# A change to a kernel

A Trainium2 kernel in raw Bass. Each change is traced through the code before it is run; then its result is given, and at the end why.

## The inputs

From the reference program:

~~~python
D_MODEL = 1024
BATCH = 1
SEQ = 512
DEPTH = 1
HEAD_DIM = 64
HEADS_PER_GROUP = 4
DILATED_GROUPS = ((128, 1), (512, 4), (2048, 16))
N_GROUPS = len(DILATED_GROUPS)
N_ATTN_HEADS = N_GROUPS * HEADS_PER_GROUP
ATTN_WIDTH = N_ATTN_HEADS * HEAD_DIM
ATTN_OUT_WIDTH = HEADS_PER_GROUP * HEAD_DIM
ROT_DIM = HEAD_DIM // 4
ROPE_THETA = 500000.0
BLOCK = 128
POOL_WINDOWS = (2, 4, 8, 16)
POOL_GROUP_WIDTH = 128
POOL_WIDTH = len(POOL_WINDOWS) * POOL_GROUP_WIDTH
N_BRANCHES = 2
IN_WIDTH = 3 * ATTN_WIDTH + POOL_WIDTH + N_BRANCHES * D_MODEL
D_FF = 2816
RMS_EPS = 1e-6
DEPTH_2 = 2
N_A_LAYERS = DEPTH_2 // 2
N_B_LAYERS = DEPTH_2 - N_A_LAYERS
RET_HEADS = 4
RET_QK_DIM = 256
RET_V_DIM = 512
RET_WIDTH = RET_HEADS * RET_V_DIM
RET_QK_WIDTH = RET_HEADS * RET_QK_DIM
RET_CHUNK = 128
ROPE_BASE = 10000.0
SB_HEADS = 8
SB_QK_DIM = 128
SB_V_DIM = 256
SB_QK_WIDTH = SB_HEADS * SB_QK_DIM
SB_WIDTH = SB_HEADS * SB_V_DIM
SB_BLOCK = 128
EPS = 1e-6
_drawn_inputs = setup_inputs
def setup_inputs(seed=0):
    out = dict(first_inputs(seed))
    for name, value in second_inputs(seed + 1).items():
        if name != "x":
            out[name + "_2"] = value
    return out
def setup_inputs(seed=0):
    import zlib
    import numpy as np
    out = dict(_drawn_inputs(seed))
    spreads = {}
    factors = {'ffn1_norm': 3.145,
     'mix_norm': 2.907,
     'pool_scale': 3.282,
     'ffn2_norm': 4.103,
     'ret_norm_post_2': 3.319,
     'kv_norm_2': 4.507,
     'sb_norm_pre_2': 4.259,
     'sb_norm_post_2': 4.973}
    for name, (base, spread) in spreads.items():
        noise = np.random.default_rng([zlib.crc32(name.encode()), seed]).standard_normal(out[name].shape)
        drawn = base * np.exp(spread * noise) if base else spread * noise
        out[name] = __import__('jax').numpy.asarray(drawn.astype(out[name].dtype))
    for name, factor in factors.items():
        out[name] = (out[name] * factor).astype(out[name].dtype)
    return out
~~~

## The kernel

This version passes the check below. Parts that the changes do not touch are left out, as marked.

~~~python
from contextlib import ExitStack, contextmanager
import numpy as np
import concourse.bass as bass
from concourse import mybir
F32 = mybir.dt.float32
F32R = mybir.dt.float32r
ALU = mybir.AluOpType
ACT = mybir.ActivationFunctionType
AX_X = mybir.AxisListType.X
P = 128
TOK = 512
D = 1024
DC = D // P
# ... lines 14 to 16 left out
SLAB = 16 * BLK
RING = 2
BANKS = 4
EPS = 1e-6
# ... lines 21 to 24 left out
KEYS = TOK + 2 * P
POOL_WINDOWS = (2, 4, 8, 16)
PAD = max(POOL_WINDOWS)
RET_HEADS, RET_KC, RET_VC = 4, 2, 4
SB_HEADS, SB_VC = 8, 2
TB = TOK // P
TRI = [TOK - P * m for m in range(TB)]
TRI_AT = [sum(TRI[:m]) for m in range(TB)]
# ... lines 33 to 35 left out
GAINS = ["ffn1_norm", "mix_norm", "ffn2_norm", "final_norm", "ret_norm_pre_2", "ret_norm_post_2",
         "kv_norm_2", "sb_norm_pre_2", "sb_norm_post_2"]
class Count:
    def __init__(self):
        self.k, self.turn, self.per = 0, None, 0
    def at(self, extra=0):
        return self.k + extra if self.turn is None else self.turn * self.per + (self.k + extra)
    def landed(self):
        first = 16 * (self.k // RING + 1)
        return first if self.turn is None else self.turn * (16 * self.per // RING) + first
    def next(self, by=1):
        self.k += by
        return self.at()
# ... lines 49 to 58 left out
def block_kernel(nc, dram, out):
    with ExitStack() as ctx:
        def sb(name, shape, dt=F32, scope=ctx):
            return scope.enter_context(nc.sbuf_tensor(name, shape, dt))
        def sem(name):
            return ctx.enter_context(nc.semaphore(name))
# ... lines 65 to 68 left out
        x_hi = sb("x_hi", [P, DC, TOK], F32R)
        x_lo = sb("x_lo", [P, DC, TOK], F32R)
        tmp = sb("tmp", [P, 6 * TOK])
        ssq = sb("ssq", [P, TOK])
        rstd = sb("rstd", [P, TOK])
        gains = sb("gains", [P, len(GAINS), DC])
        pool_scale = sb("pool_scale", [P, len(POOL_WINDOWS)])
        ident = sb("ident", [P, P])
# ... lines 77 to 93 stand in the diff
            pool_hi = sb("pool_hi", [P, 4, TOK], F32R, scope)
            pool_lo = sb("pool_lo", [P, 4, TOK], F32R, scope)
            with ExitStack() as inner:
                qk_hi = sb("qk_hi", [P, 2, N_GROUPS, TOK], F32R, inner)
                qk_lo = sb("qk_lo", [P, 2, N_GROUPS, TOK], F32R, inner)
                va_hi = sb("va_hi", [P, TB, N_GROUPS, 256], F32R, inner)
# ... lines 100 to 112 left out
        with ExitStack() as scope:
            y_ret = sb("y_ret", [P, DC, TOK], F32, scope)
# ... lines 115 to 124 left out
        with ExitStack() as scope:
            y_sb = sb("y_sb", [P, DC, TOK], F32, scope)
            kv_hi = sb("kv_hi", [P, DC, TOK], F32R, scope)
            kv_lo = sb("kv_lo", [P, DC, TOK], F32R, scope)
            skq_hi = sb("skq_hi", [P, 2, TOK], F32R, scope)
            skq_lo = sb("skq_lo", [P, 2, TOK], F32R, scope)
            sv_hi = sb("sv_hi", [P, TB, 256], F32R, scope)
            sv_lo = sb("sv_lo", [P, TB, 256], F32R, scope)
            sp_hi = sb("sp_hi", [P, TRI_COLS], F32R, scope)
            sp_lo = sb("sp_lo", [P, TRI_COLS], F32R, scope)
            s_gate = sb("s_gate", [P, SB_VC, TOK], F32, scope)
            so_hi = sb("so_hi", [P, SB_VC, TOK], F32R, scope)
            so_lo = sb("so_lo", [P, SB_VC, TOK], F32R, scope)
        acc = ctx.enter_context(nc.psum_tensor("acc", [P, BANKS, TOK], F32))
# ... lines 139 to 145 stand in the diff
        const_ready = sem("const_ready")
        w_hi_ready = sem("w_hi_ready")
        w_ready = sem("w_ready")
        seg_done = sem("seg_done")
        acc_free = sem("acc_free")
        att_full = sem("att_full")
        att_free = sem("att_free")
        fn_ready = sem("fn_ready")
        prob_ready = sem("prob_ready")
        turned = sem("turned")
        stage_ready = sem("stage_ready")
        mixed = sem("mixed")
# ... lines 158 to 163 stand in the diff
        block = ctx.enter_context(nc.Block())
        @block.sync
        def _(sp):
            n = Count()
            def fetch(src, cols=SLAB):
                sp.wait_ge(w_ready, n.at(1))
                slot = n.k % RING
                sp.dma_start(raw[:, slot, 0:cols], src).then_inc(raw_landed[slot], 16)
                n.next()
            def ffn(name):
                with loop(sp, FC // 2, (n, 2)) as i:
                    for j in range(2):
                        fetch(dram[name + "_up"][2 * i + j])
                with loop(sp, DC, (n, 2)) as i:
# ... lines 178 to 184 stand in the diff
            for i in range(2):
                fetch(dram["mix_pool"][i])
            for g in range(N_GROUPS):
                fetch(dram["mix_v"][g])
            fetch(dram["pool_w"], 4 * BLK)
# ... lines 190 to 202 left out
            with loop(sp, RET_HEADS - 1, (n, 8)) as i:
                for j in range(2, 6):
                    fetch(dram["ret_head"][i, j])
                for j in range(2):
                    fetch(dram["ret_head"][i + 1, j])
                for j in range(2):
                    fetch(dram["ret_out"][i, j])
            for j in range(2, 6):
# ... lines 211 to 218 stand in the diff
            with loop(sp, SB_HEADS // 2 - 1, (n, 8)) as i:
                for j in range(2):
                    fetch(dram["sb_g"][2 * i + (j + 1)])
                    fetch(dram["sb_out"][2 * i + j])
                    fetch(dram["sb_kq"][2 * i + (j + 2)])
# ... lines 224 to 227 left out
            for c in range(DC):
                sp.wait_ge(h_ready, c + 1)
                sp.dma_start(out[:, c, :], h[:, c, :]).then_inc(out_landed, 16)
            sp.wait_ge(out_landed, 16 * DC)
        FFN_SEGS = FC * 2 + DC * 2
        MIX_SEGS = 3 * 2 + 3 * 2 + 2 * 2 + 4 + 3 * 2 + DC * 4 + DC
        @block.gpsimd
# ... lines 235 to 241 stand in the diff
            pool.wait_ge(seg_done, 2 * FFN_SEGS + MIX_SEGS)
            for dst, name in ((rope_b, "rope_b"), (decay, "decay")):
                pool.dma_start(dst[:], dram[name]).then_inc(ret_landed, 16)
        @block.scalar
        def _(act):
            n, s, u, b = Count(), Count(), Count(), Count()
            val, turn = Count(), Count()
            def prep():
                slot = n.k % RING
                act.wait_ge(raw_landed[slot], n.landed())
                if s.k:
                    act.wait_ge(seg_done, s.at())
                nc.scalar.activation(w_hi[:, slot, :], raw[:, slot, :], ACT.Copy).then_inc(w_hi_ready, 1)
                n.next()
            def split_val(dst, src):
                act.wait_ge(val_ready, val.next())
                nc.scalar.activation(dst, src, ACT.Copy).then_inc(hi_ready, 1)
# ... lines 259 to 268 stand in the diff
                    split_val(dst[:, c, :], t(c % 4))
            def ffn():
                norm(x_hi)
                with loop(act, FC // 2, (n, 2), (s, 4), (u, 4)) as i:
                    for j in range(2):
                        prep()
                        act.wait_ge(seg_done, s.at(1))
                        nc.scalar.activation(t(j), acc[:, u.k % BANKS, :], ACT.Silu).then_inc(fn_ready, 1)
                        act.wait_ge(acc_free, u.at(BANKS + 2))
                        nc.scalar.activation(g_hi[:, 2 * i + j, :], t(2 + j), ACT.Copy).then_inc(hi_ready, 1)
                        s.next(2)
                        u.next(2)
                with loop(act, DC // 4, (n, 8), (s, 8), (u, 4)):
                    for j in range(8):
# ... lines 283 to 290 stand in the diff
                split_acc(stage_hi[:, o * TOK:(o + 1) * TOK], acc[:, u.k % BANKS, :], 1)
                s.next()
                u.next()
            def rope_done(g, o):
                b.next()
# ... lines 296 to 306 left out
            def attend(a):
                def exps(k):
# ... lines 309 to 311 left out
                    nc.scalar.activation(tmp[:, at:at + KEYS], tmp[:, at:at + KEYS], ACT.Exp,
                                         bias=neg_max[:, k:k + 1],
# ... lines 314 to 353 left out
            with loop(act, DC // 4, (n, 6), (s, 16), (u, 16), (val, 4)) as i:
                for j in range(2):
# ... lines 356 to 358 left out
                    for k in range(2):
                        prep()
                        for o in range(2):
                            act.wait_ge(seg_done, s.next())
                            nc.scalar.activation(t(4 + o), acc[:, u.k % BANKS, :], ACT.Sigmoid).then_inc(fn_ready, 1)
                            u.next()
                        split_val(m_hi[:, 4 * i + (2 * j + k), :], t(2 * k))
            with loop(act, DC // 4, (n, 2), (s, 4), (u, 4)):
                for j in range(2):
                    prep()
# ... lines 369 to 376 stand in the diff
            def ret_rope(o):
                prep()
                rope_split_b(o)
                s.next(2)
# ... lines 381 to 388 left out
            def gate(dst):
                prep()
                for o in range(2):
                    act.wait_ge(acc_free, u.next() + BANKS)
                    nc.scalar.activation(dst[:, o, :], dst[:, o, :], ACT.Silu).then_inc(fn_ready, 1)
# ... lines 394 to 421 left out
                    u.next(4)
            for o in range(2):
                ret_rope(o)
            with loop(act, RET_HEADS - 1, (n, 8), (s, 20), (u, 20), (b, RET_BANKS), (val, 2 * RET_KC + RET_VC)):
# ... lines 426 to 435 stand in the diff
                    split_acc(skq_hi[:, o, :], acc[:, u.k % BANKS, :], 1)
                    s.next()
                    u.next()
            def sb_v():
                prep()
                for o in range(2):
                    split_acc(sv_hi[:, 2 * o:2 * o + 2, :],
                              acc[:, u.k % BANKS, :].rearrange("p (k c) -> p k c", k=2), 1)
                    s.next()
                    u.next()
            z, e = tmp[:, 0:TRI_COLS], tmp[:, TRI_COLS:2 * TRI_COLS]
            def sb_soft():
                b.next(TB)
                act.wait_ge(val_ready, val.next())
                nc.scalar.activation(e, e, ACT.Exp).then_inc(act_step, 1)
                act.wait_ge(act_step, step.next())
                nc.scalar.activation(e, e, ACT.Ln, bias=1.0).then_inc(fn_ready, 1)
# ... lines 453 to 462 left out
            def sb_body(first, last):
# ... lines 464 to 468 left out
                for o in range(2):
                    act.wait_ge(acc_free, u.next() + BANKS)
                    nc.scalar.activation(s_gate[:, o, :], s_gate[:, o, :], ACT.Silu).then_inc(fn_ready, 1)
# ... lines 472 to 475 left out
                if not last:
                    sb_kq()
                sb_gated()
                if not last:
# ... lines 480 to 497 stand in the diff
                slot = n.k % RING
                dve.wait_ge(w_hi_ready, n.at(1))
                tt(w_lo[:, slot, :], raw[:, slot, :], w_hi[:, slot, :].bitcast(F32), ALU.subtract).then_inc(w_ready, 1)
                n.next()
            def link(ins):
                ins.then_inc(dve_step, 1)
                dve.wait_ge(dve_step, step.next())
            def low(dst, src, hi_part, done=op_ready):
                dve.wait_ge(hi_ready, hi.next())
                tt(dst, src, hi_part.bitcast(F32), ALU.subtract).then_inc(done, 1)
                if done is op_ready:
# ... lines 509 to 535 stand in the diff
                        dve.wait_ge(fn_ready, fn.next())
                        dve.wait_ge(seg_done, s.next(2))
# ... lines 538 to 543 stand in the diff
                    for j in range(4):
                        prep()
                        prep()
                        dve.wait_ge(seg_done, s.next(2))
# ... lines 548 to 566 stand in the diff
                settle()
                low(stage_lo[:, cols], acc[:, u.k % BANKS, :], stage_hi[:, cols])
                tt(t(o), acc[:, u.k % BANKS, :], rope_a[:, 0, :], ALU.mult).then_inc(acc_free, 1)
                s.next()
                u.next()
            def rope_done(g, o, split_after):
                dve.wait_ge(att_full, b.next())
                tt(t(2 + o), att[:, (b.k - 1) % BANKS, :], rope_a[:, 1, :], ALU.mult).then_inc(att_free, 1)
                dve.wait_ge(att_free, b.at(BANKS))
                dve.wait_ge(acc_free, u.at(BANKS - split_after))
                tt(t(o), t(o), t(2 + o), ALU.add).then_inc(val_ready, 1)
# ... lines 578 to 588 left out
            def attend(a):
# ... lines 590 to 599 left out
                def stage(k):
                    at, bank = KEYS * (k % 2), u.k + 2 * k
# ... lines 602 to 613 left out
                for k in range(UNITS):
                    if k + 2 < UNITS:
                        scores(k + 2)
                    done = step.at()
# ... lines 618 to 629 left out
            for i, window in enumerate(POOL_WINDOWS):
# ... lines 631 to 641 left out
                src, reach = rows[0], 1
                while reach < window:
                    dst = rows[2] if src is rows[1] else rows[1]
                    link(tt(dst[:, PAD:], src[:, PAD:], src[:, PAD - reach:width - reach], ALU.add))
                    src, reach = dst, 2 * reach
# ... lines 647 to 669 left out
            with loop(dve, DC // 4, (n, 6), (s, 16), (u, 16), (fn, 8), (hi, 4), (op, 4)) as i:
                for j in range(2):
# ... lines 672 to 678 left out
                    for k in range(2):
                        prep()
                        s.next(2)
                        for o in range(2):
                            dve.wait_ge(fn_ready, fn.next())
                            tt(t(2 * k + o), t(4 + o), t(2 * k + o), ALU.mult).then_inc(acc_free, 1)
                            u.next()
                        dve.wait_ge(acc_free, u.at(BANKS))
                        tt(t(2 * k), t(2 * k), t(2 * k + 1), ALU.add).then_inc(val_ready, 1)
                        low(m_lo[:, 4 * i + (2 * j + k), :], t(2 * k), m_hi[:, 4 * i + (2 * j + k), :])
            nc.vector.memset(ssq[:], 0.0).then_inc(ssq_ready, 1)
            sq.next()
            with loop(dve, DC // 4, (n, 2), (s, 4), (u, 4), (step, 4), (sq, 4)) as i:
                for j in range(2):
                    prep()
                    for o in range(2):
                        c = 4 * i + (2 * j + o)
                        dve.wait_ge(seg_done, s.next())
# ... lines 697 to 708 stand in the diff
                settle()
                x1, x2 = acc[:, u.k % BANKS, :], acc[:, (u.k + 1) % BANKS, :]
                u.next(2)
                cos, sin = rope_b[:, 0, :], rope_b[:, 1, :]
                tt(t(0), x1, cos, ALU.mult)
                tt(t(1), x2, sin, ALU.mult)
                tt(t(2), x1, sin, ALU.mult)
                tt(t(3), x2, cos, ALU.mult).then_inc(acc_free, 2)
            def rope_sums(o, since=0):
                dve.wait_ge(acc_free, u.at(BANKS - since))
                tt(t(0), t(0), t(1), ALU.subtract).then_inc(val_ready, 1)
                tt(t(2), t(2), t(3), ALU.add).then_inc(val_ready, 1)
# ... lines 721 to 740 left out
            def ret_body(head, last):
# ... lines 742 to 762 left out
                for c in range(RET_VC):
                    ins = tt(r_out[:, c, :], r_out[:, c, :], att[:, (b.k - 1) % BANKS, :], ALU.subtract)
# ... lines 765 to 770 left out
                for c in range(RET_VC):
                    dve.wait_ge(fn_ready, fn.next())
                    ins = tt(r_out[:, c, :], r_out[:, c, :], r_gate[:, c, :], ALU.mult)
# ... lines 774 to 778 left out
                dve.wait_ge(dve_step, gated)
                for c in range(RET_VC):
                    tt(r_out[:, c, :], r_out[:, c, :], rstd[:], ALU.mult).then_inc(val_ready, 1)
# ... lines 782 to 788 left out
                    rope_sums(1)
                for j in range(2):
                    prep()
                    for o in range(4):
                        c = 4 * j + o
# ... lines 794 to 799 stand in the diff
            with loop(dve, RET_HEADS - 1, (n, 8), (s, 20), (u, 20), (b, RET_BANKS), (fn, RET_VC + 1),
                      (hi, 4 + TB + RET_VC + 2 * RET_KC), (step, 2 + 3 + 1), (sq, RET_VC),
# ... lines 802 to 830 stand in the diff
                for o in range(2):
                    low(skq_lo[:, o, :], acc[:, u.k % BANKS, :], skq_hi[:, o, :], acc_free)
                    s.next()
                    u.next()
            def sb_v():
                prep()
                for o in range(2):
                    low(sv_lo[:, 2 * o:2 * o + 2, :], acc[:, u.k % BANKS, :].rearrange("p (k c) -> p k c", k=2),
                        sv_hi[:, 2 * o:2 * o + 2, :], acc_free)
                    s.next()
                    u.next()
            def sb_out(first, last):
                for c in range(first, last):
                    dve.wait_ge(seg_done, s.next())
                    tt(y_sb[:, c, :], acc[:, u.k % BANKS, :], y_sb[:, c, :], ALU.add).then_inc(acc_free, 1)
                    u.next()
# ... lines 847 to 852 left out
            def sb_body(first, last):
                prep()
                settle()
                for m in range(TB):
                    at, bank = TRI_AT[m], b.k % BANKS
# ... lines 858 to 875 left out
                for m in range(TB):
                    zm = z[:, TRI_AT[m]:TRI_AT[m] + TRI[m]]
                    dve.wait_ge(att_full, b.next())
                    tt(zm, zm, att[:, (b.k - 1) % BANKS, 0:TRI[m]], ALU.subtract).then_inc(att_free, 1)
# ... lines 880 to 882 left out
                for d in range(SB_VC):
                    dve.wait_ge(att_full, b.next())
                    dve.wait_ge(fn_ready, fn.next())
                    tt(s_gate[:, d, :], s_gate[:, d, :], att[:, (b.k - 1) % BANKS, :], ALU.mult).then_inc(att_free, 1)
                for d in range(SB_VC):
                    low(so_lo[:, d, :], s_gate[:, d, :], so_hi[:, d, :])
# ... lines 889 to 903 stand in the diff
            op, sq, prob = Count(), Count(), Count()
            staged = Count()
            mm = nc.tensor.matmul
            def slab():
                pe.wait_ge(w_ready, n.at(RING + 1))
                slot = n.k % RING
                n.next()
                return lambda i, width=BLK: (w_hi[:, slot, i * width:(i + 1) * width],
                                             w_lo[:, slot, i * width:(i + 1) * width])
            def bank():
                pe.wait_ge(acc_free, u.at(1))
                u.next()
                return acc[:, (u.k - 1) % BANKS, :]
            def side_bank():
                pe.wait_ge(att_free, b.at(1))
                b.next()
                return att[:, (b.k - 1) % BANKS, :]
            def passes(dst, still, move, first, last):
                mm(dst, still[0], move[0], start=first, stop=False)
                mm(dst, still[0], move[1], start=False, stop=False)
                return mm(dst, still[1], move[0], start=False, stop=last)
            def project(w, first_block, x, chunks=DC, wait=None):
                dst = bank()
                for c in range(chunks):
                    if wait is not None:
                        pe.wait_ge(op_ready, op.at(wait - op.k + c + 1))
                    last = passes(dst, w(first_block + c), (x[0][:, c, :], x[1][:, c, :]), c == 0, c == chunks - 1)
                last.then_inc(seg_done, 1)
            def values(x, blocks):
                w = slab()
                for k in range(TB):
                    if k % 2 == 0:
                        dst = bank()
                    for c in range(DC):
                        last = passes(dst[:, 256 * (k % 2):256 * (k % 2) + 256],
                                      (x[0][:, c, blocks[k]], x[1][:, c, blocks[k]]), w(c, 256), c == 0, c == DC - 1)
                    if k % 2:
                        last.then_inc(seg_done, 1)
            def mean_square(skip=0, mean=mean_d):
                pe.wait_ge(ssq_ready, sq.at())
                dst = side_bank()
                b.next(skip)
                mm(dst, mean[:], ssq[:], start=True, stop=True).then_inc(att_full, 1 + skip)
            x = (x_hi, x_lo)
            def pair(wait=None):
                w = slab()
                dst = bank(), bank()
                for c in range(DC):
                    if wait is not None:
                        pe.wait_ge(op_ready, wait + c + 1)
                    for o in range(2):
                        last = passes(dst[o], w(o * DC + c), (x[0][:, c, :], x[1][:, c, :]), c == 0, c == DC - 1)
                        if c == DC - 1:
                            last.then_inc(seg_done, 1)
            def ffn(adds):
                sq.next(adds)
                mean_square()
                at = op.k
                op.next(DC)
                with loop(pe, FC // 2, (n, 2), (u, 4), (op, 2)):
                    for j in range(2):
                        pair(at if j == 0 else None)
                    op.next(2)
                with loop(pe, DC // 4, (n, 8), (u, 4)):
                    for j in range(4):
                        dst = bank()
                        for half in range(2):
                            w = slab()
                            k0 = half * FC // 2
                            if j == 0:
                                pe.wait_ge(op_ready, op.at(k0 + FC // 2 - FC))
                            for k in range(FC // 2):
                                last = passes(dst, w(k), (g_hi[:, k0 + k, :], g_lo[:, k0 + k, :]),
                                              k0 + k == 0, k0 + k == FC - 1)
                            last.then_inc(seg_done, 1)
            pe.wait_ge(const_ready, 1)
            ffn(DC)
            plain = [slice(P * k, P * k + P) for k in range(TB)]
# ... lines 982 to 984 left out
            normed = op.k
# ... lines 986 to 1008 left out
            def attend(a):
# ... lines 1010 to 1028 left out
                first = u.k
# ... lines 1030 to 1086 left out
            op.next(DC)
            with loop(pe, DC // 4, (n, 2), (u, 4)):
                for j in range(2):
                    w = slab()
                    project(w, 0, (m_hi, m_lo), wait=at if j == 0 else None)
# ... lines 1092 to 1102 stand in the diff
                for m in range(TB):
                    dst = side_bank()
                    for c in range(RET_KC):
                        ins = passes(dst[:, 0:TRI[m]], (rqk_hi[:, 1, c, plain[m]], rqk_lo[:, 1, c, plain[m]]),
                                     (rqk_hi[:, 0, c, P * m:], rqk_lo[:, 0, c, P * m:]), c == 0, c == RET_KC - 1)
                    ins.then_inc(att_full, 1)
# ... lines 1109 to 1111 left out
                pe.wait_ge(op_ready, op.at())
                pe.wait_ge(acc_free, u.at(BANKS - 2))
                for c in range(RET_VC):
                    dst = side_bank()
                    for m in range(TB):
                        cols = slice(TRI_AT[m], TRI_AT[m] + TRI[m])
                        ins = passes(dst[:, P * m:], (rv_hi[:, m, P * c:P * c + P], rv_lo[:, m, P * c:P * c + P]),
                                     (rs_hi[:, cols], rs_lo[:, cols]), m == 0, m == TB - 1)
                    ins.then_inc(att_full, 1)
                pair()
                pe.wait_ge(op_ready, op.next())
                mm(side_bank(), mean_v[:], t(4), start=True, stop=True).then_inc(att_full, 1)
# ... lines 1124 to 1129 left out
                normed = op.k
                op.next(RET_VC)
                if not last:
                    op.next(2 * RET_KC)
                for j in range(2):
                    w = slab()
# ... lines 1136 to 1153 stand in the diff
                project(w, 0, kv)
                project(w, DC, x)
            def sb_out():
                pe.wait_ge(op_ready, op.at())
                w = slab()
# ... lines 1159 to 1165 stand in the diff
                pair()
                if not first:
                    sb_out()
                pe.wait_ge(op_ready, op.next())
                for m in range(TB):
                    dst = side_bank()
                    for k in range(m, TB):
# ... lines 1173 to 1175 left out
                        ins = mm(dst[:, P * (k - m):TRI[m]], still[:], sp_lo[:, cols], start=False, stop=k == TB - 1)
                    ins.then_inc(att_full, 1)
                if not last:
                    sb_kq()
                pe.wait_ge(op_ready, op.next())
                pe.wait_ge(acc_free, u.at(BANKS - 2 - (0 if first else DC) - (0 if last else 2)))
                for d in range(SB_VC):
                    dst = side_bank()
                    for m in range(TB):
                        cols = slice(TRI_AT[m], TRI_AT[m] + TRI[m])
                        ins = passes(dst[:, P * m:], (sv_hi[:, m, P * d:P * d + P], sv_lo[:, m, P * d:P * d + P]),
                                     (sp_hi[:, cols], sp_lo[:, cols]), m == 0, m == TB - 1)
                    ins.then_inc(att_full, 1)
# ... lines 1189 to 1196 stand in the diff
                    sb_body(False, False)
            sb_body(False, True)
            sb_out()
            sq.next(DC)
            mean_square()
# ... lines 1202 to 1206 left out
def lay_out(a):
# ... lines 1208 to 1241 left out
    kv, sbi, sbo = a["w_kv_2"], a["sb_w_in_2"][0], tiles(a["sb_w_out_2"][0])
# ... lines 1243 to 1251 left out
def constants():
# ... lines 1253 to 1277 left out
    first = np.arange(1, PAD + 1, dtype=f)
# ... lines 1279 to 1287 left out
def kernel(**inputs):
# ... lines 1289 to 1293 left out
    arrays, dram = {}, {}
    for name, a in laid.items():
        a = np.ascontiguousarray(a)
        arrays[f"in_{name}"] = a
        dram[name] = nc.dram_tensor(f"in_{name}", a.shape, mybir.dt.from_np(a.dtype), kind="ExternalInput").ap()
# ... lines 1299 to 1302 left out
~~~

## The check

Each version is built for the chip and then run in the instruction-level simulator with its race detector on. The run must end, and the outputs must be finite and agree with the reference within bounds. A version can fail by a data race, a semaphore race, a deadlock, NaN or inf, wrong values, a read of memory that it has not written, or a refusal by the build. The simulator fills memory that was never written with NaN and refuses most reads of bytes that still belong to an earlier tile. The race detector takes semaphore waits and drains, with what follows from them, as order. Queue order serves between TensorE's matmuls and transposes, except in the row-tile case below; on another engine it does not order a compute instruction's write after an earlier compute instruction's read, whatever the distance. It also counts as data races, when nothing orders them, two engines on one PSUM bank and 32-partition quadrant, reads included; two matmuls from different row tiles of one tiling mode into one bank and quadrant; and two Pool instructions in which different Q7 cores both read or both write the same 16 partitions, the cores being counted from each operand's start partition. A wait on an engine's compute instruction covers its earlier compute instructions. Most reads of SBUF or PSUM bytes last written under another tensor's name are refused, padding included.

## Change 1, to the kernel above

~~~diff
--- before.py
+++ after.py
@@ -77,17 +77,22 @@
         mean_d = sb("mean_d", [P, P])
         mean_v = sb("mean_v", [P, P])
         diag_neg = sb("diag_neg", [P, P])
-        signs = sb("signs", [P, 3, P])
         rot_r = sb("rot_r", [P, P], F32R)
         tri_r = sb("tri_r", [P, P], F32R)
         ones_r = sb("ones_r", [P, P], F32R)
         eps = sb("eps", [P, 1])
+        signs = tmp[:, 4 * TOK:4 * TOK + 3 * P].rearrange("p (k c) -> p k c", k=3)
         o_tok = rstd[:].rearrange("p (k d) -> p k d", d=HEAD)
         def t(i, width=TOK):
             return tmp[:, i * TOK:i * TOK + width]
         with ExitStack() as scope:
             g_hi = sb("g_hi", [P, FC, TOK], F32R, scope)
             g_lo = sb("g_lo", [P, FC, TOK], F32R, scope)
+            gsq = sb("gsq", [P, TOK], F32, scope)
+            mean_eps = sb("mean_eps", [P, P], F32, scope)
+            gain_sq = sb("gain_sq", [P, DC], F32, scope)
+            gain_ret = sb("gain_ret", [P, DC], F32, scope)
+            eps_sq = sb("eps_sq", [P, 1], F32, scope)
         with ExitStack() as scope:
             o_hi = sb("o_hi", [P, 2, TOK], F32R, scope)
             o_lo = sb("o_lo", [P, 2, TOK], F32R, scope)
@@ -139,7 +144,7 @@
         att = ctx.enter_context(nc.psum_tensor("att", [P, BANKS, TOK], F32))
         raw_landed = [sem(f"raw_landed{i}") for i in range(RING)]
         const_landed = sem("const_landed")
-        x_landed = sem("x_landed")
+        x_landed = [sem(f"x_landed{c}") for c in range(DC)]
         mix_landed = sem("mix_landed")
         ret_landed = sem("ret_landed")
         out_landed = sem("out_landed")
@@ -158,6 +163,7 @@
         val_ready = sem("val_ready")
         hi_ready = sem("hi_ready")
         op_ready = sem("op_ready")
+        sq_ready = sem("sq_ready")
         ssq_ready = sem("ssq_ready")
         dve_step = sem("dve_step")
         h_ready = sem("h_ready")
@@ -178,7 +184,7 @@
                     for j in range(2):
                         fetch(dram[name + "_down"][2 * i + j], FC // 2 * BLK)
             for c in range(DC):
-                sp.dma_start(h[:, c, :], dram["x"][:, c, :]).then_inc(x_landed, 16)
+                sp.dma_start(h[:, c, :], dram["x"][:, c, :]).then_inc(x_landed[c], 16)
             ffn("ffn1")
             for g in range(N_GROUPS):
                 fetch(dram["mix_qk"][0, g])
@@ -211,8 +217,8 @@
                 fetch(dram["ret_head"][RET_HEADS - 1, j])
             for j in range(2):
                 fetch(dram["ret_out"][RET_HEADS - 1, j])
+            fetch(dram["sb_v"][0])
             fetch(dram["sb_kq"][0])
-            fetch(dram["sb_v"][0])
             fetch(dram["sb_g"][0])
             fetch(dram["sb_kq"][1])
             fetch(dram["sb_v"][1])
@@ -235,7 +241,7 @@
         def _(pool):
             for dst, name in ((gains, "gains"), (pool_scale, "pool_scale"), (ident, "ident"), (mean_d, "mean_d"),
                               (mean_v, "mean_v"), (diag_neg, "diag_neg"), (signs, "signs")):
-                pool.dma_start(dst[:], dram[name]).then_inc(const_landed, 16)
+                pool.dma_start(dst if name == "signs" else dst[:], dram[name]).then_inc(const_landed, 16)
             pool.wait_ge(seg_done, FFN_SEGS)
             for dst, name in ((rope_a, "rope_a"), (band, "band"), (classes, "classes"), (rcount, "rcount")):
                 pool.dma_start(dst[:], dram[name]).then_inc(mix_landed, 16)
@@ -259,10 +265,14 @@
             def split_acc(dst, src, seg):
                 act.wait_ge(seg_done, s.at(seg))
                 nc.scalar.activation(dst, src, ACT.Copy).then_inc(hi_ready, 1)
-            def std_of(skip=0):
+            def std_of(skip=0, bias=eps):
                 bank = b.k % BANKS
                 act.wait_ge(att_full, b.next(1 + skip))
-                nc.scalar.activation(t(5), att[:, bank, :], ACT.Sqrt, bias=eps[:]).then_inc(fn_ready, 1)
+                nc.scalar.activation(t(5), att[:, bank, :], ACT.Sqrt, bias=bias[:]).then_inc(fn_ready, 1)
+            def square(c, src):
+                if c >= 4:
+                    act.wait_ge(ssq_ready, sq.at(c - 3))
+                nc.scalar.activation(t(c % 4), src, ACT.Square).then_inc(sq_ready, 1)
             def norm(dst):
                 std_of()
                 for c in range(DC):
@@ -283,8 +293,13 @@
                         prep()
                         s.next()
                     u.next(4)
+            sq = Count()
+            for c in range(DC):
+                act.wait_ge(x_landed[c], 16)
+                square(c, h[:, c, :])
+            sq.next(DC + 2 * (1 + DC) + 1 + DC + RET_HEADS * RET_VC + DC)
+            prep()
             act.wait_ge(const_ready, 1)
-            prep()
             ffn()
             norm(x_hi)
             def rope_split(o):
@@ -369,8 +384,10 @@
                     s.next(2)
                 u.next(4)
             ffn()
+            std_of(bias=eps_sq)
+            for c in range(DC):
+                split_val(x_hi[:, c, :], t(c % 4))
             std_of()
-            norm(x_hi)
             def rope_split_b(o):
                 for c in range(RET_KC):
                     split_val(rqk_hi[:, o, c, :], t(2 * c))
@@ -426,10 +443,19 @@
                 ret_body(False)
             ret_body(True)
             std_of()
-            std_of()
             for c in range(DC):
-                split_val(x_hi[:, c, :], t(2 * (c % 2)))
-                split_val(kv_hi[:, c, :], t(2 * (c % 2) + 1))
+                act.wait_ge(val_ready, val.next())
+                nc.scalar.activation(y_ret[:, c, :], h[:, c, :], ACT.Square).then_inc(sq_ready, 1)
+            norm(kv_hi)
+            prep()
+            for c in range(2):
+                split_val(x_hi[:, c, :], t(c % 4))
+            for k in range(TB):
+                split_acc(sv_hi[:, k, :], acc[:, u.k % BANKS, 0:256], 1)
+                s.next()
+                u.next()
+            for c in range(2, DC):
+                split_val(x_hi[:, c, :], t(c % 4))
             def sb_kq():
                 prep()
                 for o in range(2):
@@ -480,18 +506,20 @@
                     sb_v()
             act_step, step = sem("act_step"), Count()
             sb_kq()
-            sb_v()
             sb_body(True, False)
             with loop(act, SB_HEADS // 2 - 1, (n, 8), (s, 28), (u, 28), (b, 2 * (2 * TB + SB_VC)),
                       (val, 4), (step, 4)):
                 for j in range(2):
                     sb_body(False, False)
             sb_body(False, True)
+            for c in range(DC):
+                act.wait_ge(acc_free, u.next() + BANKS)
+                square(c, y_sb[:, c, :])
             std_of()
         @block.vector
         def _(dve):
             n, s, u, b = Count(), Count(), Count(), Count()
-            fn, hi, step, sq, prob, mix, op = (Count() for _ in range(7))
+            fn, hi, step, sq, prob, mix, op, squared = (Count() for _ in range(8))
             tt = nc.vector.tensor_tensor
             stt = nc.vector.scalar_tensor_tensor
             def prep():
@@ -509,27 +537,38 @@
                     op.next()
             def settle():
                 dve.wait_ge(op_ready, op.at())
-            def add_square(src, first):
+            def add_square(src, first, weight=None):
                 if first:
                     tt(ssq[:], src, src, ALU.mult).then_inc(ssq_ready, 1)
                 else:
                     dve.wait_ge(ssq_ready, sq.at())
                     link(tt(t(4), src, src, ALU.mult))
+                    if weight is not None:
+                        stt(gsq[:], t(4), weight, gsq[:], ALU.mult, ALU.add)
                     tt(ssq[:], ssq[:], t(4), ALU.add).then_inc(ssq_ready, 1)
+                sq.next()
+            def sum_square(c):
+                dve.wait_ge(sq_ready, squared.next())
+                if c == 0:
+                    nc.vector.tensor_copy(ssq[:], t(0)).then_inc(ssq_ready, 1)
+                else:
+                    dve.wait_ge(ssq_ready, sq.at())
+                    tt(ssq[:], ssq[:], t(c % 4), ALU.add).then_inc(ssq_ready, 1)
                 sq.next()
             def rstd_of(skip=0):
                 dve.wait_ge(fn_ready, fn.next())
                 nc.vector.reciprocal(rstd[:], t(5)).then_inc(att_free, 1 + skip)
                 dve.wait_ge(att_free, b.next(1 + skip) + BANKS)
-            def norm(gain, dst_hi, dst_lo):
+            def norm_chunks(gain, dst_hi, dst_lo, first=0, last=DC):
+                settle()
+                for c in range(first, last + 1):
+                    if c < last:
+                        stt(t(c % 4), h[:, c, :], gain[:, c:c + 1], rstd[:], ALU.mult, ALU.mult).then_inc(val_ready, 1)
+                    if c > first:
+                        low(dst_lo[:, c - 1, :], t((c - 1) % 4), dst_hi[:, c - 1, :])
+            def ffn(gain, final=False):
                 rstd_of()
-                for c in range(DC + 1):
-                    if c < DC:
-                        stt(t(c % 4), h[:, c, :], gains[:, gain, c:c + 1], rstd[:], ALU.mult, ALU.mult).then_inc(val_ready, 1)
-                    if c:
-                        low(dst_lo[:, c - 1, :], t((c - 1) % 4), dst_hi[:, c - 1, :])
-            def ffn(gain):
-                norm(gain, x_hi, x_lo)
+                norm_chunks(gains[:, gain, :], x_hi, x_lo)
                 with loop(dve, FC // 2, (n, 2), (s, 4), (u, 4), (fn, 2), (hi, 2), (op, 2)) as i:
                     for j in range(2):
                         prep()
@@ -538,6 +577,8 @@
                         tt(t(2 + j), t(j), acc[:, (u.k + 1) % BANKS, :], ALU.mult).then_inc(acc_free, 2)
                         u.next(2)
                         low(g_lo[:, 2 * i + j, :], t(2 + j), g_hi[:, 2 * i + j, :])
+                if final:
+                    link(nc.vector.memset(gsq[:], 0.0))
                 nc.vector.memset(ssq[:], 0.0).then_inc(ssq_ready, 1)
                 sq.next()
                 with loop(dve, DC // 4, (n, 8), (s, 8), (u, 4), (step, 4), (sq, 4)) as i:
@@ -548,19 +589,19 @@
                         stt(h[:, 4 * i + j, :], acc[:, u.k % BANKS, :], 0.5, h[:, 4 * i + j, :],
                             ALU.mult, ALU.add).then_inc(acc_free, 1)
                         dve.wait_ge(acc_free, u.next() + BANKS)
-                        add_square(h[:, 4 * i + j, :], False)
+                        add_square(h[:, 4 * i + j, :], False, gain_sq[:, bass.ds(4 * i + j, 1)] if final else None)
             nc.vector.memset(eps[:], EPS).then_inc(w_ready, RING)
+            for c in range(DC):
+                sum_square(c)
             dve.wait_ge(const_landed, 7 * 16)
             nc.vector.tensor_copy(rot_r[:], signs[:, 0, :]).then_inc(acc_free, BANKS)
             nc.vector.tensor_copy(tri_r[:], signs[:, 1, :]).then_inc(att_free, BANKS)
             nc.vector.tensor_copy(ones_r[:], signs[:, 2, :]).then_inc(const_ready, 1)
             dve.wait_ge(const_ready, 1)
-            dve.wait_ge(x_landed, 16 * DC)
-            for c in range(DC):
-                add_square(h[:, c, :], c == 0)
             prep()
             ffn(0)
-            norm(1, x_hi, x_lo)
+            rstd_of()
+            norm_chunks(gains[:, 1, :], x_hi, x_lo)
             dve.wait_ge(mix_landed, 4 * 16)
             def rope_split(o):
                 cols = slice(o * TOK, (o + 1) * TOK)
@@ -697,12 +738,19 @@
                         tt(h[:, c, :], acc[:, u.k % BANKS, :], h[:, c, :], ALU.add).then_inc(acc_free, 1)
                         dve.wait_ge(acc_free, u.next() + BANKS)
                         add_square(h[:, c, :], False)
-            ffn(2)
+            final, ret = gains[:, 3, :], gains[:, 4, :]
+            tt(gain_sq[:], final, final, ALU.mult)
+            tt(gain_ret[:], final, ret, ALU.mult)
+            nc.vector.memset(eps_sq[:], EPS * EPS)
+            link(nc.vector.tensor_scalar(mean_eps[:], mean_d[:], EPS, None, ALU.mult))
+            ffn(2, True)
+            rstd_of()
+            norm_chunks(gain_ret[:], x_hi, x_lo)
+            settle()
             rstd_of()
             for c in range(DC):
-                link(stt(h[:, c, :], h[:, c, :], gains[:, 3, c:c + 1], rstd[:], ALU.mult, ALU.mult))
-                add_square(h[:, c, :], c == 0)
-            norm(4, x_hi, x_lo)
+                ins = stt(h[:, c, :], h[:, c, :], final[:, c:c + 1], rstd[:], ALU.mult, ALU.mult)
+            link(ins)
             dve.wait_ge(ret_landed, 2 * 16)
             def rope_products(o):
                 dve.wait_ge(seg_done, s.next(2))
@@ -794,6 +842,9 @@
                         dve.wait_ge(seg_done, s.next())
                         tt(y_ret[:, c, :], acc[:, u.k % BANKS, :], y_ret[:, c, :], ALU.add).then_inc(acc_free, 1)
                         u.next()
+                        if last:
+                            dve.wait_ge(acc_free, u.at(BANKS))
+                            add_square(y_ret[:, c, :], c == 0)
             link(nc.vector.memset(y_ret[:], 0.0))
             for o in range(2):
                 ret_rope(o)
@@ -802,29 +853,26 @@
                       (op, TB + 1 + RET_VC + 2 * RET_KC)) as head:
                 ret_body(head, False)
             ret_body(RET_HEADS - 1, True)
-            def post_norm(y, gain, final):
-                dve.wait_ge(acc_free, u.at(BANKS))
-                for c in range(DC):
-                    add_square(y[:, c, :], c == 0)
+            def post_norm(y, gain, done):
                 rstd_of()
-                for c in range(DC):
-                    link(stt(t(c % 4), y[:, c, :], gains[:, gain, c:c + 1], rstd[:], ALU.mult, ALU.mult))
-                    if final:
-                        tt(h[:, c, :], h[:, c, :], t(c % 4), ALU.add).then_inc(h_ready, 1)
-                    else:
-                        link(tt(h[:, c, :], h[:, c, :], t(c % 4), ALU.add))
-                        add_square(h[:, c, :], c == 0)
-            post_norm(y_ret, 5, False)
+                for c in range(DC + 1):
+                    if c < DC:
+                        stt(t(c % 4), y[:, c, :], gains[:, gain, c:c + 1], rstd[:], ALU.mult, ALU.mult).then_inc(dve_step, 1)
+                        step.next()
+                    if c:
+                        dve.wait_ge(dve_step, step.at(-1 if c < DC else 0))
+                        tt(h[:, c - 1, :], h[:, c - 1, :], t((c - 1) % 4), ALU.add).then_inc(done, 1)
+            settle()
+            post_norm(y_ret, 5, val_ready)
             rstd_of()
-            for c in range(DC + 1):
-                if c < DC:
-                    settle()
-                    for k, gain in enumerate((7, 6)):
-                        stt(t(2 * (c % 2) + k), h[:, c, :], gains[:, gain, c:c + 1], rstd[:], ALU.mult,
-                            ALU.mult).then_inc(val_ready, 1)
-                if c:
-                    low(x_lo[:, c - 1, :], t(2 * ((c - 1) % 2)), x_hi[:, c - 1, :])
-                    low(kv_lo[:, c - 1, :], t(2 * ((c - 1) % 2) + 1), kv_hi[:, c - 1, :])
+            norm_chunks(gains[:, 6, :], kv_hi, kv_lo)
+            prep()
+            norm_chunks(gains[:, 7, :], x_hi, x_lo, 0, 2)
+            for k in range(TB):
+                low(sv_lo[:, k, :], acc[:, u.k % BANKS, 0:256], sv_hi[:, k, :], acc_free)
+                s.next()
+                u.next()
+            norm_chunks(gains[:, 7, :], x_hi, x_lo, 2)
             link(nc.vector.memset(y_sb[:], 0.0))
             def sb_kq():
                 prep()
@@ -889,15 +937,19 @@
                 if not last:
                     sb_v()
             sb_kq()
-            sb_v()
             sb_body(True, False)
             with loop(dve, SB_HEADS // 2 - 1, (n, 8), (s, 28), (u, 28), (b, 2 * (2 * TB + SB_VC)),
                       (fn, 2 * (1 + SB_VC)), (hi, 2 * (2 + SB_VC + 4)), (op, 2 * (2 + SB_VC))):
                 for j in range(2):
                     sb_body(False, False)
             sb_body(False, True)
-            sb_out(0, DC)
-            post_norm(y_sb, 8, True)
+            settle()
+            for c in range(DC):
+                sb_out(c, c + 1)
+                if c:
+                    sum_square(c - 1)
+            sum_square(DC - 1)
+            post_norm(y_sb, 8, h_ready)
         @block.tensor
         def _(pe):
             n, u, b = Count(), Count(), Count()
@@ -1092,11 +1144,13 @@
                     project(w, DC, (m_hi, m_lo))
             ffn(1 + DC)
             sq.next(1 + DC)
+            pe.wait_ge(ssq_ready, sq.at())
+            dst = side_bank()
+            mm(dst, mean_d[:], gsq[:], start=True, stop=False)
+            mm(dst, mean_eps[:], ssq[:], start=False, stop=True).then_inc(att_full, 1)
             mean_square()
-            sq.next(DC)
-            mean_square()
+            normed = op.k
             op.next(DC)
-            pe.wait_ge(op_ready, op.at())
             def ret_body(last):
                 values(x, plain)
                 pe.wait_ge(op_ready, op.at())
@@ -1136,18 +1190,19 @@
                     for o in range(4):
                         project(w, 4 * o, (rv_hi, rv_lo), 4, wait=normed if j + o == 0 else None)
             for o in range(2):
-                pair()
+                pair(normed if o == 0 else None)
                 op.next(RET_KC)
-            pe.wait_ge(op_ready, op.at())
             with loop(pe, RET_HEADS - 1, (n, 8), (u, 20), (b, RET_BANKS), (op, TB + 1 + RET_VC + 2 * RET_KC),
                       (sq, RET_VC)):
                 ret_body(False)
             ret_body(True)
-            for c in range(2):
-                sq.next(DC)
-                mean_square()
-            op.next(2 * DC)
-            pe.wait_ge(op_ready, op.at())
+            sq.next(DC)
+            mean_square()
+            dst = side_bank()
+            for c in range(DC):
+                pe.wait_ge(sq_ready, DC + c + 1)
+                ins = mm(dst, mean_d[:], y_ret[:, c, :], start=c == 0, stop=c == DC - 1)
+            ins.then_inc(att_full, 1)
             kv = (kv_hi, kv_lo)
             def sb_kq():
                 w = slab()
@@ -1159,7 +1214,7 @@
                 for c in range(DC):
                     project(w, SB_VC * c, (so_hi, so_lo), SB_VC)
             def sb_body(first, last):
-                pe.wait_ge(acc_free, u.at(BANKS - 2))
+                pe.wait_ge(acc_free, u.at(BANKS - (0 if first else 2)))
                 for m in range(TB):
                     passes(side_bank()[:, 0:TRI[m]], (skq_hi[:, 0, plain[m]], skq_lo[:, 0, plain[m]]),
                            (skq_hi[:, 1, P * m:], skq_lo[:, 1, P * m:]), True, True).then_inc(att_full, 1)
@@ -1189,8 +1244,19 @@
                 if not last:
                     values(kv, plain)
                 op.next(SB_VC)
-            sb_kq()
-            values(kv, plain)
+            w = slab()
+            dst = [bank() for k in range(TB)]
+            for c in range(DC):
+                pe.wait_ge(op_ready, op.next())
+                for k in range(TB):
+                    last = passes(dst[k][:, 0:256], (kv_hi[:, c, plain[k]], kv_lo[:, c, plain[k]]), w(c, 256),
+                                  c == 0, c == DC - 1)
+                    if c == DC - 1:
+                        last.then_inc(seg_done, 1)
+            w = slab()
+            project(w, 0, kv)
+            project(w, DC, x, wait=op.k)
+            op.next(DC)
             sb_body(True, False)
             with loop(pe, SB_HEADS // 2 - 1, (n, 8), (u, 28), (b, 2 * (2 * TB + SB_VC)), (op, 2 * (2 + SB_VC))):
                 for j in range(2):
~~~

### Trace

1. Hunks in order.
 - `signs` becomes a view of `tmp`, columns 2048 to 2431. `gsq`, `mean_eps`, `gain_sq`, `gain_ret`, `eps_sq` join the `g_hi` scope.
 - `x_landed` becomes 8 semaphores; `sq_ready` is new.
 - SP fetches `sb_v[0]` before `sb_kq[0]`.
 - ScalarE: `std_of(bias)`, `square`, initial squares, `std_of(bias=eps_sq)`, squares of `h` into `y_ret`, early `sv` splits, final squares of `y_sb`.
 - VectorE: count `squared`, `sum_square`, weighted `add_square`, `norm_chunks`, combined final/retention norm, pipelined `post_norm`, reordered start of the last layer, final `sum_square` calls.
 - TensorE: a gsq/ssq matmul pair, `pair(normed)`, a mean over eight `y_ret` chunks, four-bank `sv` projection.

2. Space. Globals: `h`, `raw`, `w_hi`, `w_lo` 65536 if sized as their use suggests, `x_hi`/`x_lo` 32768, `tmp` 12288, `ssq`/`rstd` 4096. Small ones: gains 288, pool_scale 16, four matrices 2048, three F32R matrices 1536, eps 4. Sum 118580. The scope has 2 x 45056 + 2048 + 512 + 32 + 32 + 4 = 92740. Total 211320, against about 208 KiB. It fits, apart from unseen padding and declarations.

3. `signs` in `tmp`. The DMA writes bytes of t(4); the early squares write t(0) to t(3). The copies wait on `const_landed` 112, and `dve.wait_ge(const_ready, 1)` follows them before t(4) is rewritten. Same tensor name, so the reads are legal.

4. Initial squares. ScalarE waits `x_landed[c]` 16 and writes t(c % 4). At c=4 it waits `ssq_ready` 1, at c=7 it waits 4, so the old t has been read. VectorE `sum_square(c)` waits `sq_ready` at `squared.next()`: 1, 2, ..., 8. Both sides agree; afterwards `sq_ready` = 8 and `squared.k` = 8.

5. Weighted squares. Does `gsq` update in place safely? `gsq` is cleared under `link`. Each trip waits `ssq_ready` at `sq.at()`, and that increment follows the previous `stt` on `gsq`, so it covers it. TensorE waits the same semaphore. The mathematics: mean(h²g²) + EPS·mean(h²) + EPS² is the composed norm's denominator. The two matmuls use start, then stop, in one bank.

6. Do `rope_b` and `decay`, loaded when the second FFN's segments end, hit `gsq` or `eps_sq` at scope offset 90112 and up? The declarations are left out. The shapes used suggest 75776 bytes of working tensors plus 4096 for `rope_b`; how large `decay` is cannot be read. The printed lines do not show an overlap.

7. Two roots in a row. The second `std_of` overwrites t(5) after ScalarE waited on `val_ready` increments issued behind VectorE's `reciprocal`. VectorE's second `reciprocal` into `rstd` follows `settle()`, which covers the chunk reads. `h` is rescaled, then `link(ins)` covers all eight. TensorE's `pair(normed)` waits normed + c + 1, one low part per chunk.

8. `ssq_ready` counts. VectorE: 8 + 9 + 9 + 9 + 16 + 8 = 59. ScalarE: `DC + 2 * (1 + DC) + 1 + DC + RET_HEADS * RET_VC + DC` = 8 + 18 + 9 + 16 + 8 = 59. TensorE after its `sq.next(DC)`: also 59. These match.

9. `post_norm`, t slots. Before `stt(c)`, the last `dve_step` wait was for `stt(c-2)`, which covers the add of c-4 that read the slot. At c=8, `step.at(0)` covers stt(7). The slots close on that wait.

10. Squares of `h`. Each add increments `val_ready`; ScalarE then writes `y_ret[:, c, :]` with `.then_inc(sq_ready, 1)`. Eight of these take `sq_ready` from 8 to 16. TensorE waits `DC + c + 1`: 9, 10, ..., 16, right. `y_ret` was read by the preceding `stt(c)`, covered by `val_ready`. VectorE does not consume these eight through `sum_square`, so `squared.k` should be checked at its next use.

11. The `sv` start. TensorE fills four banks and waits `op_ready` once per kv chunk. Its segments come in bank order; ScalarE reads bank k after its segment while TensorE is in other banks. hi order on both engines: 8 kv, 2 x, 4 sv, 6 x. `project(w, DC, x, wait=op.k)` waits op.k + c + 1. `u.at(BANKS - (0 if first else 2))` requires all banks because kq is now last. VectorE preps the kq slab after its x chunks, and nothing those chunks need waits on that slab. No cycle.

12. Final squares, writer side. For c=0 ScalarE waits `acc_free` for `y_sb` chunk 0, then `square(0, ...)` writes t(0) and takes `sq_ready` from 16 to 17. c=1 makes 18, c=7 makes 24.

13. Final squares, reader side. VectorE runs `sb_out(0, 1)`, `sb_out(1, 2)`, then `sum_square(0)`. Its wait is `dve.wait_ge(sq_ready, squared.next())`. The only statement that advances `squared` is this one, and it ran eight times at the start. Neither the new retention-end code nor `post_norm` nor `norm_chunks` advances it. The left-out lines are unchanged code and cannot name a count introduced here. So the wait is for 9, while `sq_ready` is at least 16 since step 10. It passes at once.

14. Does another line order the two? `tensor_copy(ssq[:], t(0))` on VectorE follows a `seg_done` wait for segment c=1, which TensorE increments without waiting for ScalarE's square. The `acc_free` edge runs from VectorE to ScalarE, the wrong direction. For c=4, ScalarE waits `ssq_ready` 60, again VectorE to ScalarE. Middle trip c=3: the wait is 12, needed 20. Last trip: 16, needed 24. Every ScalarE write of t(c % 4) and VectorE's read of it are unordered. The engines are synchronised only through semaphores, as the Trainium skill's overview states.

15. Consequence. t(0) still holds `z` data in bytes written under `tmp`, so the read is neither unwritten nor foreign. No increment is missing, so nothing hangs. The sum may be wrong, but the race exists on every schedule, whatever the timing. It is not a semaphore race: only ScalarE increments `sq_ready`, in order.

16. Weighing. Space, the early norms, the four-bank projection and the counts `ssq_ready`, `val_ready`, `hi_ready` and `op_ready` hold on the printed lines. The certain fault is the stale `squared` count, eight too low at the end. The forecast is a data race on t(0) to t(3) between ScalarE's final squares and VectorE's `sum_square`; wrong values would come second.

Verdict before the run: it fails with a data race (chance of passing: 4 in 100).

### Result

The version failed with a data race.

~~~text
RaceCondition: Single-core race (core 0)
READ(tmp) without proper synchronization with prior op WRITE(tmp) which is Activation instruction #630, but this READ is only synchronized with Activation instructions through #629.
Prior Instruction I-1672 : ACT Activation wait:S[acc_free]>=393 out=[dt.float32@tmp_set:[[3072, 128], [1, 512]]] in=[dt.float32@y_sb_set:[[4096, 128], [1, 512]], 0, 1, 0] func=ActivationFunctionType.Square  update:S[sq_ready]++1
Current Instruction I-4067 : DVE TensorCopy wait:S[sq_ready]>=9 out=[dt.float32@ssq_set:[[512, 128], [1, 512]]] in=[dt.float32@tmp_set:[[3072, 128], [1, 512]]]  update:S[ssq_ready]++1
~~~

## Trying a fix

Step 13 found it. The message's `DVE TensorCopy` waits for `sq_ready` 9, its prior `ACT` `Square` (I-1672) increments to 17, and #629 is one instruction short. `squared` must skip the eight retention squares that only TensorE consumes; advancing it beside `post_norm(y_ret, 5, val_ready)` records them where they occur.

~~~diff
--- before.py
+++ after.py
@@ -865,4 +865,5 @@
             settle()
             post_norm(y_ret, 5, val_ready)
+            squared.next(DC)
             rstd_of()
             norm_chunks(gains[:, 6, :], kv_hi, kv_lo)
~~~

After the skip the final waits are 17 to 24, exactly the increments of ScalarE's eight last squares. No cycle arises: square c = 4 needs `ssq_ready` 60, which `sum_square(0)` gives after wait 17, and segments for later chunks need only `acc_free`. `post_norm` slots and TensorE's count of 67 also agree. No space or instruction is added. The remaining risk is a fault in the last norm, or wrong values, that the race hid. Chance of passing: 88 in 100.

The patched version passed the check.

The pass confirms that the eight last waits, now 17 to 24, order each read of t(c % 4) behind its square; the patched version was not run on a chip. The patch cures the fault, adds no more order than those reads need, and gives up no part of the change. The line could as well stand just before the last loop of `sum_square`. TensorE's total of 67 rests partly on left-out lines.

## Why change 1 failed

The rule is that a wait for at least a count orders a read behind a write only if the increments that it counts include the write's own or one ordered after the write, such as that of a later compute instruction of the same engine. Here the count left out eight earlier increments meant for another consumer, so each wait was one that was already met. The simulator's race detector applies this rule, and the Trainium skill's overview agrees that engines synchronise only through semaphores.

Before the change, VectorE's `add_square` computed and summed the last squares itself, so no square passed between engines there. A chip is exposed too, since VectorE can sum stale `tmp` data into `ssq` and spoil the last norm. How often it would was not run.

The trace in hindsight. Step 13 decided it, and step 14, which ruled out another edge, holds as well.

Some steps rest on unseen lines: step 2 assumes sizes for `h`, `raw`, `w_hi` and `w_lo`; step 6 leaves the `decay` overlap open; in step 8, TensorE's 59 needs the mix norm's 9 and the retention advances, which are left out. The patched version has the same space and layout, so its pass settles the build and overlap doubts for the check. It also bears out the `ssq_ready` count and the four-bank start. The trace named no second, separate fault, and the run showed none.

To carry over. When a change lets one semaphore serve several phases with different consumers, recount each consumer's own counter at every phase, adding the increments that only another engine waited for; a counter left behind turns later waits into ones already met.
